# A change to a kernel

A Trainium2 kernel in raw Bass. Each change is traced through the code before it is run; then its result is given, and at the end why.

## The inputs

From the reference program:

~~~python
D_MODEL = 1024
BATCH = 1
SEQ = 256
DEPTH = 4
DEC_BATCH = 8
DEC_SEQ = 1
PAST_LEN = 1024
PAGE_SIZE = 128
N_MIXERS = 3
N_A = (DEPTH + 2) // 3
N_B = (DEPTH + 1) // 3
N_C = DEPTH // 3
EPS = 1e-6
F32 = jnp.float32
M_DINNER = 2 * D_MODEL
M_HEADDIM = 64
M_HEADS = M_DINNER // M_HEADDIM
M_GROUPS = 4
M_DSTATE = 128
M_CONV = 4
M_GN = M_GROUPS * M_DSTATE
M_CONV_DIM = M_DINNER + 2 * M_GN
M_PROJ = M_DINNER + M_CONV_DIM + M_HEADS
M_CHUNK = 128
N_HEADS = 16
HEAD_DIM = D_MODEL // N_HEADS
KV_HEADS = 4
HPG = N_HEADS // KV_HEADS
KV_DIM = KV_HEADS * HEAD_DIM
CMP_BLOCK = 32
CMP_STRIDE = 16
SEL_BLOCK = 64
SEL_TOPK = 16
WINDOW = 512
SEL_QBLK = 32
WIN_QBLK = 128
NSA_PROJ = N_HEADS * HEAD_DIM + 6 * KV_DIM + 3 * N_HEADS
SCALE = HEAD_DIM ** -0.5
REL_BUCKETS = 32
REL_MAX_DIST = 128
H_DK = 128
H_HEADS = D_MODEL // H_DK
H_DV = D_MODEL // H_HEADS
H_CHUNK = 32
MOE_GROUPS = 4
MOE_EPG = 4
MOE_EXPERTS = MOE_GROUPS * MOE_EPG
MOE_TOPK = 2
MOE_FF = 512
~~~

The reference program's inputs, by name, type and shape:

~~~text
x_prompt: float32 [1, 256, 1024]
x_sample: float32 [8, 1, 1024]
state_ssm: float32 [2, 8, 32, 64, 128]
state_conv: float32 [2, 8, 3, 3072]
cache_kv_cmp: float32 [1, 80, 128, 2, 4, 64]
cache_kv_sel: float32 [1, 80, 128, 2, 4, 64]
cache_kv_win: float32 [1, 8, 512, 2, 4, 64]
state_hgrn: float32 [1, 8, 8, 128, 128]
page_table: int32 [8, 8]
norm_g: float32 [4, 2, 1024]
rel_table: float32 [32, 16]
m_w_in: float32 [2, 1024, 5152]
m_conv_w: float32 [2, 4, 3072]
m_conv_b: float32 [2, 3072]
m_dt_bias: float32 [2, 32]
m_a_log: float32 [2, 32]
m_d: float32 [2, 32]
m_norm_g: float32 [2, 2048]
m_w_out: float32 [2, 2048, 1024]
n_w_in: float32 [1, 1024, 2608]
n_q_g: float32 [1, 64]
n_k_g: float32 [1, 3, 64]
n_cmp_pe: float32 [1, 2, 32, 64]
n_cmp_w1: float32 [1, 2, 2048, 64]
n_cmp_w2: float32 [1, 2, 64, 64]
n_w_out: float32 [1, 1024, 1024]
h_w_in: float32 [1, 1024, 4096]
h_lb: float32 [4, 1024]
h_norm_g: float32 [1, 128]
h_w_out: float32 [1, 1024, 1024]
moe_w_rg: float32 [4, 1024, 4]
moe_b_rg: float32 [4, 4]
moe_w_re: float32 [4, 1024, 16]
moe_b_re: float32 [4, 16]
moe_w1: float32 [4, 16, 1024, 512]
moe_w3: float32 [4, 16, 1024, 512]
moe_w2: float32 [4, 16, 512, 1024]
~~~

## The kernel

This version passes the check below. Parts that the changes do not touch are left out, as marked.

~~~python
import math
from contextlib import ExitStack, contextmanager
import numpy as np
import concourse.bass as bass
from concourse import mybir
ALU = mybir.AluOpType
ACT = mybir.ActivationFunctionType
AX = mybir.AxisListType
F32 = mybir.dt.float32
I32 = mybir.dt.int32
U32 = mybir.dt.uint32
D = 1024
# ... lines 13 to 35 left out
NE = 16
# ... lines 37 to 89 left out
    off, at = {}, 0
# ... lines 91 to 115 left out
    def one(self):
        self.n += self.step
        return self.sem, self.step
# ... lines 119 to 122 left out
    def at(self, k):
        return self.sem, self.start + k * self.step
# ... lines 125 to 132 left out
class Core:
# ... lines 134 to 139 left out
    def count(self, name, step=1):
        if name not in self.counts:
            self.counts[name] = Count(self.ctx.enter_context(self.nc.semaphore(name)), step)
        return self.counts[name]
    @contextmanager
    def own(self):
        def count(name, step=1, soft=False):
            if name not in self.owned:
                spare = self.spare.setdefault((step, soft), [])
                if spare:
                    c = spare.pop()
                else:
                    c = Count(self.ctx.enter_context(self.nc.semaphore(f"own_{self.made}")), step)
                    self.made += 1
                c.start, c.soft = c.n, soft
                self.owned[name] = c
            return self.owned[name]
# ... lines 157 to 172 left out
        self.core = core
# ... lines 174 to 208 left out
def build(nc, I, O):
    with ExitStack() as ctx:
        core = Core(nc, ctx)
        sb, count, bank = core.sb, core.count, core.bank
# ... lines 213 to 249 left out
        for layer in range(4):
# ... lines 251 to 255 left out
            elif layer == 1:
# ... lines 257 to 263 left out
        pe_done, act_done, dve_done = count("pe_done"), count("act_done"), count("dve_done")
# ... lines 265 to 273 left out
        def first_norm():
            with core.own() as owned, ExitStack() as st:
                x_in, consts_in = [owned(f"x_in{q}", 16) for q in range(4)], owned("consts_in", 16)
                sq, rs = sb("f_sq", [128, KT, T], ctx=st), sb("f_rs", [128, QT4], ctx=st)
                with core.block() as block:
# ... lines 279 to 289 left out
                    def _(act):
                        act.wait_ge(*dve_done.at(4))
                        nc.scalar.activation(rs[:, 0:1], eps[:, 0:1], ACT.Sqrt)
                        for c in range(KT):
                            act.wait_ge(*x_in[c // 2].at(1))
                            nc.scalar.activation(sq[:, c], xT[:, c], ACT.Square).then_inc(*act_done.one())
                        act.wait_ge(*pe_done.at(1))
                        nc.scalar.activation(rs[:], bank[0][:, 0:QT4], ACT.Sqrt, bias=eps[:, 0:1], scale=1.0 / D).then_inc(*act_done.one())
                    @block.tensor
                    def _(pe):
# ... lines 300 to 302 left out
                        for c in range(KT):
                            pe.wait_ge(*act_done.at(c + 1))
                            mm = sum_quarters(0, c, sq[:, c])
                        mm.then_inc(*pe_done.one())
                        keep_warm(ones, xT[:, 0], 2)
                        pe.wait_ge(*dve_done.at(6))
                        spread_quarters(rs[:]).then_inc(*pe_done.one())
                    @block.vector
                    def _(dve):
# ... lines 312 to 317 left out
                        dve.wait_ge(*act_done.at(KT + 1))
# ... lines 319 to 352 left out
        def turn_logits(lgT):
            for t, a in enumerate((T - 128, 0, 128)):
# ... lines 355 to 361 left out
        for layer in range(4):
# ... lines 363 to 367 left out
            elif layer == 1:
# ... lines 369 to 379 left out
def ssd_layer(env, count, j, layer):
    (nc, core, I, O, W, cst, par, xT, uT, eps, scratch, linker, ident, ones, w_dt) = (
        env[k] for k in ("nc", "core", "I", "O", "W", "cst", "par", "xT", "uT", "eps", "scratch", "linker", "ident", "ones", "w_dt"))
# ... lines 383 to 425 left out
    with ExitStack() as st:
# ... lines 427 to 461 left out
        with core.block() as block:
# ... lines 463 to 574 left out
            def _(pe):
                env["keep_warm"](ones, xT[:, 0], 1)
                def tile(p):
# ... lines 578 to 582 left out
                    elif 3 < p < ZED + 3:
                        pe.wait_ge(*tile_taken.at(p - 3))
                    elif p >= ZED + 3:
# ... lines 586 to 635 left out
                def states(u):
# ... lines 637 to 640 left out
                    elif u % 2:
# ... lines 642 to 729 left out
            def _(act):
# ... lines 731 to 832 left out
                for u in range(UNITS):
# ... lines 834 to 838 left out
                    elif u % 2 == 0:
                        zed_out(u // 2 - 1)
                    elif u >= 3:
# ... lines 842 to 1024 left out
def moe(env, layer):
    (nc, core, I, O, W, cst, par, xT, uT, eps, scratch, linker, ident, ones) = (
        env[k] for k in ("nc", "core", "I", "O", "W", "cst", "par", "xT", "uT", "eps", "scratch", "linker", "ident", "ones"))
    count, bank = core.count, core.bank
    pe_done, act_done, dve_done = (count(n) for n in ("pe_done", "act_done", "dve_done"))
    n = f"e{layer}_"
    TT = 3
    tok0 = (T - 128, 0, 128)
    PAIR = 2 * CAP
    PAIRS = NE // 2
    FOUR = 4
    with ExitStack() as st:
        def sb(name, shape, dt=F32):
            return core.sb(n + name, shape, dt, st)
        lg = sb("lg", [128, TT, 20])
        m4 = sb("m4", [128, TT, 4])
        ex = sb("ex", [128, TT, 5, 4])
        v = sb("v", [128, TT, 8])
        ahead = sb("ahead", [128, TT * 5, 4, 4])
        rank = sb("rank", [128, TT, 5, 4])
        top = sb("top", [128, TT * 5])
        comb = sb("comb", [128, TT, 16])
        taken = sb("taken", [128, TT + 1, NE])
        row = sb("row", [128, TT * NE])
        most = sb("most", [128, 1])
        crowded = sb("crowded", [1, 1], mybir.dt.int32)
        u_nat = sb("u_nat", [128, TT, EK, 128])
        to_row = sb("to_row", [128, 2, TT, 2, CAP])
        to_first = sb("to_first", [128, NE, NB])
        room = sb("room", [128, 6280])
        facing, dec_w = sb("facing", [128, 2, 2, CAP]), sb("dec_w", [128, NB])
# ... lines 1056 to 1062 stand in the diff
            r, turn = n % QUEUE, n // QUEUE
            if r < SLOTS:
                fill = first + SLOTS * turn + r
                s = fill % SLOTS
                return W.ring[:, s], W.full[s], W.free[s], 1, fill // SLOTS
            s = r - SLOTS
            return W.late[:, s], W.late_full[s // 2], W.late_free[s // 2], 2, FILLS * layer + turn
        def number(p, key):
            return PARTS_OF_PAIR * p + PART.index(key)
        def rows_of(p, key):
            buf = place(number(p, key))[0]
            return buf.rearrange("p (f c) -> p f c", c=D) if key[0] == "moe_w2" else buf.rearrange("p (k c) -> p k c", c=FF)
        def in_room(at, shape):
            size = math.prod(shape[1:])
            names = "abcd"[:len(shape) - 1]
            flat = room[0:shape[0], at:at + size]
            return flat.rearrange(f"p ({' '.join(names)}) -> p {' '.join(names)}", **dict(zip(names, shape[1:])))
        combT, combb = in_room(0, [16, T]), in_room(264, [128, NE, T])
        hs, sl = in_room(4488, [128, 4, T]), in_room(5544, [128, 2, T])
        d_comb = scratch("scr_comb", [16, T])
        w_row = in_room(0, [128, TT, 2, CAP])
        from_row = in_room(384, [PAIR, T])
        pos, base = sb("pos", [128, 2, NE]), sb("base", [128, TT, NE])
        held = sb("held", [128, 2, NE])
        spot, jump, bound = (sb(name, [128, 2, PAIRS]) for name in ("spot", "jump", "bound"))
        slot, weight = sb("slot", [128, TT, PAIRS]), sb("weight", [128, TT, PAIRS])
# ... lines 1089 to 1095 left out
        x_dec = u_nat[:, 0].rearrange("p k (e r) -> p k e r", e=NE)
        turns, slot_weight = in_room(0, [PAIR, 2, 128]), in_room(256, [PAIR, 2])
        yg_dec, yg_far = in_room(1672, [PAIR, D]), in_room(5256, [PAIR, D])
        def back_to(t):
            return turns[:, t - 1]
        def weight_in(t):
            return slot_weight[:, t - 1:t]
        GATE, UP, HT, SPARE, Y, X = 0, 1, 2, 3, (4, 5), (6, 7)
        DEC, TURN = (HT, SPARE), ((HT, SPARE), X, Y)
        def full_at(p, key):
            _, full, _, parts, fills = place(number(p, key))
            return full.sem, 16 * parts * (fills + 1)
        def full_in(g, p, key):
            _, full, _, parts, fills = place(number(p, key))
            return full.sem, g * (16 * parts * PARTS_OF_PAIR * FOUR // QUEUE) + 16 * parts * (fills + 1)
        def free_of(p, key):
            return place(number(p, key))[2].sem, 1
        h_filled, y_filled, comb_turned = count("h_filled"), count("y_filled"), count("comb_turned")
        silu_done, u_turned, u_copied = count("silu_done"), count("u_turned"), count("u_copied")
        h_used, weighted, y_used, combT_ready = count("h_used"), count("weighted"), count("y_used"), count("combT_ready")
        comb_spread = count("comb_spread", 16)
        gate_filled, up_filled, turned, down_filled = count("gate_filled"), count("up_filled"), count("turned"), count("down_filled")
        gathered, back_filled, weights_turned = count("gathered"), count("back_filled"), count("weights_turned")
        gate_ready, hT_ready, yg_ready, from_row_ready = count("gate_ready"), count("hT_ready"), count("yg_ready"), count("from_row_ready")
        hg_ready, xg_ready, x_added, w_row_ready = count("hg_ready"), count("xg_ready"), count("x_added"), count("w_row_ready")
# ... lines 1121 to 1127 stand in the diff
        dense_total = {h_filled: 4 * NE, y_filled: 8 * NE, comb_turned: 1, silu_done: 4 * NE, h_used: 4 * NE + 2, weighted: 4 * NE + 2,
                       y_used: 8 * NE + 4, combT_ready: 2, comb_spread: 32, u_turned: EK, u_copied: EK, comb_made: 6}
        gathered_total = {gate_filled: PAIRS, up_filled: PAIRS, turned: PAIRS, down_filled: 2 * PAIRS, gathered: 2 * PAIRS,
# ... lines 1131 to 1137 stand in the diff
            for c, total in (("x_squared", KT), ("x_norm_step", 4)):
                gathered_total[norms[0][c]] = dense_total[norms[1][c]] = total
        if layer == 3:
            for way, totals in zip(y_sent, (gathered_total, dense_total)):
                totals[way] = 16 * KT
        def store_y(act, sent, ended):
            for c in range(KT):
                act.wait_ge(*ended(c))
                act.dma_start(O["yT"][:, c], xT[:, c]).then_inc(*sent.one())
        def square_x(act, norm, b, ended):
            for c in range(KT):
                act.wait_ge(*ended(c))
                if c == 0:
                    nc.scalar.activation(x_rs[:, 0:1], eps[:, 0:1], ACT.Sqrt)
                nc.scalar.activation(x_sq[:, c], xT[:, c], ACT.Square).then_inc(*norm["x_squared"].one())
            act.wait_ge(*norm["x_norm_step"].at(1))
            nc.scalar.activation(x_rs[:], bank[b][:, 0:env["QT4"]], ACT.Sqrt, bias=eps[:, 0:1], scale=1.0 / D).then_inc(*norm["x_norm_step"].one())
        def sum_x(pe, norm, b):
            for c in range(KT):
                pe.wait_ge(*norm["x_squared"].at(c + 1))
                mm = env["sum_quarters"](b, c, x_sq[:, c])
            mm.then_inc(*norm["x_norm_step"].one())
            env["keep_warm"](ones, xT[:, 0], 2)
            pe.wait_ge(*norm["x_norm_step"].at(3))
            env["spread_quarters"](x_rs[:]).then_inc(*norm["x_norm_step"].one())
# ... lines 1163 to 1165 left out
        def only(norm, *names):
            return tuple(norm[name] for name in names) if layer < 3 else ()
        def stored(way):
            return (y_sent[way],) if layer == 3 else ()
        def leave(eng, totals, counts):
            for c in counts:
                eng.sem_inc(c.sem, totals[c])
        with core.block() as block:
            @block.sync
            def _(sp):
                assert W.sent == first + SLOTS, (W.sent, first)
                assert W.late_sent == [FILLS * layer + 1] * LATE, W.late_sent
                for n in range(QUEUE, PARTS_OF_PAIR * PAIRS):
# ... lines 1179 to 1184 left out
            def _(dve):
# ... lines 1186 to 1188 left out
                dve.wait_ge(*act_done.at(1))
# ... lines 1190 to 1211 left out
                dve.wait_ge(*pe_done.at(5))
                link(nc.vector.scalar_tensor_tensor(out=row[:], in0=taken[:, 0:TT].rearrange("p t e -> p (t e)"), scalar=-float(UNTAKEN),
                                                    in1=bank[0][:, 0:TT * NE], op0=ALU.mult, op1=ALU.add))
                first, second = slice(0, PAIRS), slice(PAIRS, NE)
# ... lines 1216 to 1220 left out
                def rows_to(p):
                    a = 0 if p == PAIRS - 1 else 1
                    nc.vector.tensor_tensor(to_row[:, p % 2, a:TT].rearrange("p t e r -> p t (e r)"),
                                            cst("slot_no").rearrange("p (o r) -> p o r", o=1).to_broadcast([128, TT - a, PAIR]),
                                            slot[:, a:TT, bass.ds(p, 1)].to_broadcast([128, TT - a, PAIR]), ALU.is_equal).then_inc(*to_row_ready.one())
# ... lines 1226 to 1228 left out
                    for mask, k in ((from_prompt, 0), (from_last, 1)):
                        bound = base[:, k].rearrange("p (e q) -> p e q", e=2)[:, :, bass.ds(p, 1)].to_broadcast([128, 2, CAP])
                        nc.vector.tensor_tensor(mask[:], numbers, bound, ALU.is_ge).then_inc(*to_row_ready.one())
                def face(p):
                    dve.wait_ge(*to_row_ready.now())
                    nc.vector.tensor_tensor(facing[:].rearrange("p t e r -> p t (e r)"), to_row[:, p % 2, 1:TT].rearrange("p t e r -> p t (e r)"),
                                            bound[:, :, bass.ds(p, 1)].to_broadcast([128, 2, PAIR]), ALU.mult).then_inc(*to_row_ready.one())
                def save_places():
                    dve.wait_ge(*pe_done.at(6))
# ... lines 1238 to 1269 left out
                def fill_first(h):
                    nc.vector.tensor_copy(xg[:, 4 * h:4 * h + 4], bank[X[h]][:].rearrange("p (k r) -> p k r", k=4)).then_inc(*xg_copied.one())
                    dve.wait_ge(*xg_copied.now())
                    add_decode(h, 0)
                def fill(p):
                    def spread(mask):
                        return mask[:].rearrange("p (o e) r -> p o (e r)", o=1).to_broadcast([128, 4, PAIR])
                    dve.wait_ge(*to_row_ready.now())
                    for h in range(2):
                        dve.wait_ge(*gathered.of(p, 2, 3 + h))
                        nc.vector.tensor_tensor(xg[:, 4 * h:4 * h + 4], bank[Y[h]][:].rearrange("p (k r) -> p k r", k=4), spread(from_prompt), ALU.mult) \
                            .then_inc(*xg_copied.one())
                    for h in range(2):
                        dve.wait_ge(*xg_copied.now())
                        nc.vector.tensor_copy(v[:, 0, 7:8], v[:, 0, 5:6])
                        nc.vector.copy_predicated(xg[:, 4 * h:4 * h + 4], spread(from_last), bank[X[h]][:].rearrange("p (k r) -> p k r", k=4)) \
                            .then_inc(*xg_copied.one())
                        dve.wait_ge(*xg_copied.now())
# ... lines 1288 to 1292 left out
                def combine(done):
                    link = linker(dve, done)
                    dve.wait_ge(*act_done.at(8))
# ... lines 1296 to 1303 left out
                def pair(p, last):
# ... lines 1305 to 1308 left out
                    dve.wait_ge(*up_filled.of(p, 1, 1))
                    dve.sem_inc(*free_of(p, ("moe_w3", 1, 1)))
                    dve.wait_ge(*gate_ready.of(p, 1, 1))
                    nc.vector.tensor_tensor(hg[:], sg[:], bank[UP][:], ALU.mult).then_inc(*hg_ready.one())
                    if not last:
                        fill(p)
                        dve.wait_ge(*weights_turned.of(p, 1, 1))
                        if p == 0:
                            nc.vector.tensor_copy(dec_w[:], bank[SPARE][:, 384 - NB:384]).then_inc(*dec_turned.one())
                        facing_slots = bank[SPARE][:, 0:2 * 128].rearrange("p (t i) -> p t i", t=2)
                        nc.vector.tensor_scalar(turns[:], facing_slots, 0.0, None, ALU.not_equal).then_inc(*from_row_ready.one())
                        nc.vector.tensor_reduce(slot_weight[:], facing_slots, AX.X, ALU.max).then_inc(*from_row_ready.one())
                        if p + 1 < PAIRS - 1:
                            face(p + 1)
                        for i, b in enumerate((GATE, UP, HT, SPARE)):
                            dve.wait_ge(*back_filled.at(4 * p + i + 1))
                            nc.vector.tensor_tensor(xT[:, 2 * i:2 * i + 2, 0:LP], xT[:, 2 * i:2 * i + 2, 0:LP], bank[b][:].rearrange("p (c t) -> p c t", c=2),
                                                    ALU.add).then_inc(*x_added.one())
                def add_last():
                    dve.wait_ge(*dec_made.at(1))
                    nc.vector.tensor_tensor(xT[:, :, LP:T], xT[:, :, LP:T], bank[X[0]][:, 0:KT * NB].rearrange("p (c b) -> p c b", c=KT), ALU.add) \
                        .then_inc(*dec_added.one())
                    dve.wait_ge(*dec_added.at(1))
                    for c in range(KT):
                        dve.wait_ge(*back_filled.at(4 * (PAIRS - 1) + c + 1))
                        nc.vector.tensor_tensor(xT[:, c], xT[:, c], bank[(GATE, UP, HT, SPARE)[c % 4]][:, 0:T], ALU.add).then_inc(*x_added.one())
                def gathered_program():
# ... lines 1336 to 1348 stand in the diff
                    face(0)
                    nc.vector.memset(collect[:], 0.0).then_inc(*dec_kept.one())
                    for p in range(PAIRS):
                        pair(p, p == PAIRS - 1)
                    leave(dve, dense_total, (h_used, weighted, y_used, combT_ready, comb_made, *only(norms[1], "x_norm_step")))
                def gathered_end():
                    add_last()
                    if layer < 3:
                        norm_x(dve, norms[0])
                def dense_program():
                    combine(comb_made)
                    dve.wait_ge(*comb_turned.at(1))
                    nc.vector.tensor_copy(combT[:, 0:256], bank[1][0:16, 128:384]).then_inc(*combT_ready.one())
                    nc.vector.tensor_copy(combT[:, 256:T], bank[1][0:16, 120:128]).then_inc(*combT_ready.one())
                    dve.wait_ge(*comb_spread.at(2))
                    for _ in range(2):
                        dve.sem_inc(*h_used.one())
                        dve.sem_inc(*weighted.one())
                    for _ in range(4):
                        dve.sem_inc(*y_used.one())
                    with dve.Fori(0, PAIRS // FOUR) as turn, weighted.each(turn, 8 * FOUR, PAIRS // FOUR), h_used.each(turn, 8 * FOUR, PAIRS // FOUR), \
                            y_used.each(turn, 16 * FOUR, PAIRS // FOUR):
                        for p, j in ((p, j) for p in range(FOUR) for j in range(2)):
                            cb = combb[:, bass.ds(turn * FOUR + (p + PAIRS * j), 1)].rearrange("p e t -> p (e t)")
                            for f in range(4):
# ... lines 1374 to 1383 left out
                    if layer < 3:
                        norm_x(dve, norms[1])
                    leave(dve, gathered_total, (hg_ready, xg_ready, x_added, w_row_ready, to_row_ready, comb_done, dec_added, dec_turned, dec_kept, xg_copied, *only(norms[0], "x_norm_step")))
                first_places()
                rows_to_first(first_rows)
                link(nc.vector.tensor_reduce(most[:], bank[0][:, TT * NE:(TT + 1) * NE], AX.X, ALU.max))
                link(nc.vector.tensor_scalar(crowded[:], most[0:1], CROWDED_FROM + 0.5, None, ALU.is_gt))
                mark["crowded"] = dve_done.now()
                save_places()
                dve.wait_ge(*mark["crowded"])
                is_crowded = dve.value_load(crowded[0:1, 0:1], min_val=0, max_val=1)
                usual, rare, end, after = (f"{n}dve_{way}" for way in ("usual", "rare", "end", "after"))
                dve.br_lt(is_crowded, 1, on_true=usual, on_false=rare)
                with nc.body(usual, valid_engines=[mybir.EngineType.DVE]):
                    gathered_program()
                    dve.br(end)
                with nc.body(rare, valid_engines=[mybir.EngineType.DVE]):
                    dense_program()
                    dve.addr_align(256, max_nops=0)
                    dve.br(after)
                with nc.body(end, valid_engines=[mybir.EngineType.DVE]):
                    gathered_end()
                    dve.br(after)
                nc.switch_bb(after)
            @block.tensor
# ... lines 1409 to 1415 stand in the diff
                pe.wait_ge(*mark["logits read"])
                for k in range(3):
                    nc.tensor.matmul(bank[1][:, 0:T], ones, uT[:, k], start=True, stop=True)
                pe.wait_ge(*mark["taken"])
                at = taken[:].rearrange("p t e -> p (t e)")
                nc.tensor.matmul(bank[0][:, 0:(TT + 1) * NE], cst("earlier"), at, start=True, stop=False)
                for d in range(1, TT + 1):
                    mm = nc.tensor.matmul(bank[0][:, d * NE:(TT + 1) * NE], ones, at[:, 0:(TT + 1 - d) * NE], start=False, stop=(d == TT))
                mm.then_inc(*pe_done.one())
                nc.tensor.matmul(bank[1][:, 0:2 * NE], ones, at[:, 0:2 * NE], start=True, stop=False, skip_group_check=True)
                nc.tensor.matmul(bank[1][:, NE:2 * NE], ones, at[:, 0:NE], start=False, stop=True, skip_group_check=True).then_inc(*pe_done.one())
                def gather_first(h):
                    for c in range(4):
                        for t in (1, 2):
                            mm = nc.tensor.matmul(bank[X[h]][:, PAIR * c:PAIR * c + PAIR], u_nat[:, t, 4 * h + c],
                                                  to_row[:, 1, t].rearrange("p e r -> p (e r)"), start=(t == 1), stop=(t == 2))
                    if c == 3:
                        mm.then_inc(*gathered.one())
                def gather(p, h):
                    for t, b in ((1, Y[h]), (2, X[h])):
                        for c in range(4):
                            mm = nc.tensor.transpose(bank[b][:, PAIR * c:PAIR * c + PAIR], u_nat[:, t, 4 * h + c],
                                                     to_row[:, p % 2, t].rearrange("p e r -> p (e r)"))
                    mm.then_inc(*gathered.one())
                def gather_decode(h):
# ... lines 1441 to 1447 stand in the diff
                        for name, b in (("moe_w1", GATE), ("moe_w3", UP)):
                            for j in range(2):
                                pe.wait_ge(*full_at(p, (name, h, j)))
                            if h == 0:
                                pe.wait_ge(*x_added.at(4 * p + (1 if b == GATE else 2)))
                            for k in range(EK // 2):
                                for j in range(2):
                                    key = (name, h, j)
                                    mm = nc.tensor.matmul(bank[b][CAP * j:CAP * j + CAP, :], xg[:, EK // 2 * h + k, CAP * j:CAP * j + CAP],
                                                          rows_of(p, key)[:, k], start=(h + k == 0), stop=(h == 1 and k == EK // 2 - 1))
                                    if k == EK // 2 - 1 and not (h == 1 and j == 1):
# ... lines 1459 to 1464 stand in the diff
                        for t in range(TT):
                            mm = nc.tensor.transpose(bank[SPARE][:, tok0[t]:tok0[t] + 128], w_row[:, t].rearrange("p e r -> p (e r)"), ident)
                    else:
                        pe.wait_ge(*to_row_ready.at(4 * p + 2))
                        if p == 0:
                            pe.wait_ge(*comb_done.at(6 + 16 + 3))
                            nc.tensor.transpose(bank[SPARE][:, 256:384], to_first[:].rearrange("p e r -> p (e r)"), ident)
                        for t in range(2):
                            mm = nc.tensor.transpose(bank[SPARE][:, 128 * t:128 * t + 128], facing[:, t].rearrange("p e r -> p (e r)"), ident)
                    mm.then_inc(*weights_turned.one())
                    if last:
                        pe.wait_ge(*dec_turned.at(1))
                        pe.wait_ge(*dec_sent.at(2 * (PAIRS - 1)))
                        for c in range(KT):
                            mm = nc.tensor.matmul(bank[X[0]][:, NB * c:NB * c + NB], collect[:, 128 * c:128 * c + 128], dec_w[:], start=True, stop=True)
                        mm.then_inc(*dec_made.one())
                    else:
                        pe.wait_ge(*to_row_ready.at(4 * p + 3))
                        if p:
                            pe.wait_ge(*yg_ready.at(6 * p))
                        gather(p + 1, 0)
                    pe.wait_ge(*hg_ready.of(p, 1, 1))
                    pe.wait_ge(*x_added.at(4 * p + 3))
                    for f in range(EF):
                        mm = nc.tensor.transpose(bank[HT][:, PAIR * f:PAIR * f + PAIR], hg[:, f:FF:EF], ident)
                    mm.then_inc(*turned.one())
# ... lines 1491 to 1503 left out
                    for f in range(2):
                        for c in range(2):
                            if f == 0 and not last:
                                pe.wait_ge(*xg_copied.of(p, 4, 3 + c))
                            down(f, c)
                    for j in range(2):
                        pe.wait_ge(*full_at(p, ("moe_w2", 1, j)))
                    for c in range(2):
                        for f in (2, 3):
                            mm = down(f, c)
                        mm.then_inc(*down_filled.one())
                    if not last:
                        pe.wait_ge(*from_row_ready.at(2 * p + 1))
                        for half in range(2):
                            for k, (t, rows) in enumerate(((1, yg), (2, yg_far))):
                                pe.wait_ge(*yg_ready.at(6 * p + 3 * half + k + 1))
                                for i in (2 * half, 2 * half + 1):
                                    pe.wait_ge(*x_added.at(4 * p + i + 1))
                                    for c in (2 * i, 2 * i + 1):
                                        o = LP * (c % 2) + 128 * (t - 1)
                                        mm = nc.tensor.transpose(bank[(GATE, UP, HT, SPARE)[i]][:, o:o + 128], rows[:, 128 * c:128 * c + 128], back_to(t))
                                    if k:
                                        mm.then_inc(*back_filled.one())
                        return
                    for c in range(KT):
                        if c % 4 == 0:
                            pe.wait_ge(*yg_ready.at(6 * p + 1 + c // 4))
                        if c == 0:
                            pe.wait_ge(*from_row_ready.at(2 * p + 1))
                        pe.wait_ge(*x_added.at(4 * p + c + 1))
# ... lines 1534 to 1542 stand in the diff
                    leave(pe, dense_total, (h_filled, y_filled, comb_turned, u_turned))
                    if layer < 3:
                        sum_x(pe, norms[0], 4)
                def dense_program():
                    pe.wait_ge(*comb_made.at(6))
                    pe.wait_ge(*act_done.at(7))
                    for t in range(TT):
                        mm = nc.tensor.transpose(bank[1][0:16, 128 * t:128 * t + 128], comb[:, t], ident)
                    mm.then_inc(*comb_turned.one())
                    for k in range(EK):
                        if k >= 4:
                            pe.wait_ge(*u_copied.at(k - 3))
                        for t in range(TT):
                            mm = nc.tensor.transpose(bank[4 + k % 4][:, tok0[t]:tok0[t] + 128], u_nat[:, t, k], ident)
                        mm.then_inc(*u_turned.one())
                    pe.wait_ge(*u_copied.at(EK))
                    with pe.Fori(0, PAIRS // FOUR) as turn, h_filled.each(turn, 8 * FOUR, PAIRS // FOUR), y_filled.each(turn, 16 * FOUR, PAIRS // FOUR):
                        for p, j in ((p, j) for p in range(FOUR) for j in range(2)):
                            if j == 0:
                                for key in PART:
                                    pe.wait_ge(*full_in(turn, p, key))
                            for f in range(4):
                                pe.wait_ge(*h_used.of(turn, 8 * FOUR, 8 * p + 4 * j + f + 1))
                                for name, b in (("moe_w1", 0), ("moe_w3", 2)):
                                    for k in range(EK):
                                        w = rows_of(p, (name, k // 4, j))
                                        mm = nc.tensor.matmul(bank[b + f % 2][:, 0:T], w[:, k % 4, f:FF:EF], uT[:, k],
                                                              start=(k == 0), stop=(k == EK - 1))
                                mm.then_inc(*h_filled.one())
                            pe.wait_ge(*h_used.of(turn, 8 * FOUR, 2 + 8 * p + 4 * j + 4))
                            for c in range(8):
                                pe.wait_ge(*y_used.of(turn, 16 * FOUR, 16 * p + 8 * j + c + 1))
                                for f in range(4):
                                    w = rows_of(p, ("moe_w2", f // 2, j))
                                    mm = nc.tensor.matmul(bank[4 + c % 4][:, 0:T], w[:, f % 2, 128 * c:128 * c + 128], hs[:, f],
                                                          start=(f == 0), stop=(f == 3))
# ... lines 1579 to 1589 stand in the diff
                usual, rare, after = f"{n}usual", f"{n}rare", f"{n}after"
                pe.br_lt(is_crowded, 1, on_true=usual, on_false=rare).branch_hint(ahead)
                with nc.body(rare, valid_engines=[mybir.EngineType.PE]):
                    dense_program()
                    pe.br(after)
                with nc.body(usual, valid_engines=[mybir.EngineType.PE]):
                    gathered_program()
                    pe.br(after)
                nc.switch_bb(after)
            @block.scalar
# ... lines 1600 to 1608 stand in the diff
                act.wait_ge(*mark["exponents"])
                nc.scalar.activation(ex[:], ex[:], ACT.Exp).then_inc(*act_done.one())
                def pair(p, last):
                    act.wait_ge(*gate_filled.of(p, 1, 1))
                    act.sem_inc(*free_of(p, ("moe_w1", 1, 1)))
                    if p:
                        act.wait_ge(*dec_sent.at(2 * p))
                    nc.scalar.activation(sg[:], bank[GATE][:], ACT.Silu).then_inc(*gate_ready.one())
                    if last:
                        act.wait_ge(*weights_turned.of(p, 1, 1))
                        nc.scalar.activation(from_row[:], bank[SPARE][:, 0:T], ACT.Copy).then_inc(*from_row_ready.one())
                    act.wait_ge(*turned.of(p, 1, 1))
                    nc.scalar.activation(hT[:], bank[HT][:].rearrange("p (f r) -> p f r", f=EF), ACT.Copy).then_inc(*hT_ready.one())
                    if last:
                        return
                    for c in range(2):
                        act.wait_ge(*down_filled.of(p, 2, c + 1))
                        if c == 1:
                            act.sem_inc(*free_of(p, ("moe_w2", 1, 1)))
                        half = slice(512 * c, 512 * c + 512)
                        act.wait_ge(*from_row_ready.at(2 * p + 2))
                        nc.scalar.activation(yg[:, half], bank[Y[c]][:], ACT.Copy, scale=weight_in(1)).then_inc(*yg_ready.one())
                        nc.scalar.activation(yg_far[:, half], bank[Y[c]][:], ACT.Copy, scale=weight_in(2)).then_inc(*yg_ready.one())
                        nc.scalar.activation(yg_dec[:, half], bank[Y[c]][:], ACT.Copy).then_inc(*yg_ready.one())
                    act.wait_ge(*yg_ready.now())
                    act.wait_ge(*dec_kept.at(3))
                    for j in range(2):
                        e = p + PAIRS * j
                        act.dma_start(collect[NB * e:NB * e + NB], yg_dec[CAP * j:CAP * j + NB]).then_inc(*dec_sent.one())
                def gathered_program():
                    for p in range(PAIRS):
                        pair(p, p == PAIRS - 1)
                    leave(act, dense_total, (silu_done, comb_spread, u_copied, *only(norms[1], "x_squared"), *stored(1)))
                def gathered_end():
                    for c in range(2):
                        act.wait_ge(*down_filled.of(PAIRS - 1, 2, c + 1))
                        if c == 1:
                            act.sem_inc(*free_of(PAIRS - 1, ("moe_w2", 1, 1)))
                        nc.scalar.activation(yg[:, 512 * c:512 * c + 512], bank[Y[c]][:], ACT.Copy).then_inc(*yg_ready.one())
                    if layer < 3:
                        square_x(act, norms[0], 4, lambda c: x_added.at(4 * PAIRS + c + 1))
                    else:
                        store_y(act, y_sent[0], lambda c: x_added.at(4 * PAIRS + c + 1))
                def dense_program():
# ... lines 1653 to 1659 left out
                    with act.Fori(0, PAIRS // FOUR) as turn, silu_done.each(turn, 8 * FOUR, PAIRS // FOUR):
# ... lines 1661 to 1673 left out
                    leave(act, gathered_total, (gate_ready, hT_ready, yg_ready, from_row_ready, dec_sent, *only(norms[0], "x_squared"), *stored(0)))
# ... lines 1675 to 1689 left out
        for c, total in (*dense_total.items(), *gathered_total.items()):
            assert c.n == c.start + total, (c.sem, c.n, c.start, total)
        W.used += SLOTS * FILLS
def nsa_layer(env, count):
    (nc, core, I, O, W, cst, par, xT, uT, eps, scratch, linker, ident, ones) = (
        env[k] for k in ("nc", "core", "I", "O", "W", "cst", "par", "xT", "uT", "eps", "scratch", "linker", "ident", "ones"))
    shared, bank = core.count, core.bank
    pe_done, act_done, dve_done = (shared(n) for n in ("pe_done", "act_done", "dve_done"))
# ... lines 1698 to 1718 left out
        count(n) for n in ("vrep_done", "kcp_done", "q_turned", "c_filled", "c_dve", "c_exped", "c_turned", "c_kept"))
    TILES = 20
    ORDER = (0, 2, 4, 6, 1, 3, 5, 7)
    NORMED = tuple(range(8)) + (12, 13, 16, 17)
# ... lines 1723 to 1725 left out
    with ExitStack() as layer:
# ... lines 1727 to 1751 left out
        with ExitStack() as st:
# ... lines 1753 to 1782 left out
            def load_pages(eng, cache, b, dst, loaded, cols, waits):
# ... lines 1784 to 1788 left out
                for k, v in enumerate(numbers):
# ... lines 1790 to 1803 left out
            def load_part(eng, n):
                b, half = seq_of(n), n // (2 * NB)
                cols = slice(256 * half, 256 * half + 256)
                if n < 4:
                    free = tile_taken.at(2 * (4 + n) + 3)
                elif n < 8:
                    free = cmp_filled.at(12 if n < 6 else 14)
                elif n in (20, 21):
                    free = part_used.at(n - 5)
                elif n in (22, 23):
# ... lines 1814 to 1831 left out
            with core.block() as block:
# ... lines 1833 to 1878 left out
                def _(dve):
# ... lines 1880 to 2015 left out
                    mark["turned"] = soft_dve.now()
# ... lines 2017 to 2066 left out
                def _(pe):
# ... lines 2068 to 2309 left out
                    pe.wait_ge(*mark["turned"])
# ... lines 2311 to 2322 left out
                def _(act):
# ... lines 2324 to 2338 left out
                    def half(k):
# ... lines 2340 to 2354 left out
                    for k in range(2 * NB):
                        half(k)
# ... lines 2357 to 2393 left out
        use_no = {name: q for q, name in enumerate(uses)}
# ... lines 2395 to 2608 left out
def hgrn_layer(env, count, layer):
    (nc, core, I, O, W, cst, par, xT, uT, eps, scratch, linker, ident, ones) = (
        env[k] for k in ("nc", "core", "I", "O", "W", "cst", "par", "xT", "uT", "eps", "scratch", "linker", "ident", "ones"))
# ... lines 2612 to 2638 left out
    with ExitStack() as st:
# ... lines 2640 to 2661 left out
        def od(half):
            return sbuf[:, half].rearrange("p h v -> p (h v)")
        with core.block() as block:
            @block.sync
            def _(sp):
                def load_state(b):
                    if b >= HBS + 2:
                        sp.wait_ge(*chunk_made.at(4))
                    elif b >= HBS:
# ... lines 2671 to 2715 left out
            def _(pe):
# ... lines 2717 to 2758 left out
                def chunks(c):
                    if c == 0:
                        pe.wait_ge(*kdn_copied.at(4))
                    elif c == 2:
# ... lines 2763 to 2774 left out
                def rows(j):
# ... lines 2776 to 2781 left out
                    for i, h in enumerate(range(4 * (j % 2), 4 * (j % 2) + 4)):
# ... lines 2783 to 2794 left out
                def read_states(half):
                    pe.wait_ge(*s_done.at(4 * half + 4))
                    if half:
                        pe.wait_ge(*od_copied.at(2))
                    for h in range(HH):
                        for r in range(4):
                            b = 4 * half + r
# ... lines 2802 to 2805 left out
                def turn_decode(half):
                    pe.wait_ge(*od_copied.at(2 * half + 2))
                    if half == 0:
                        pe.wait_ge(*o_kept.at(3))
                    for h in range(HH):
                        mm = nc.tensor.transpose(bank[TURNED[half][h // 4]][:, 128 * (h % 4):128 * (h % 4) + 128], od(half)[:, 128 * h:128 * h + 128], ident)
# ... lines 2812 to 2895 left out
            def _(act):
# ... lines 2897 to 2917 left out
                def copy_decode(half):
                    act.wait_ge(*s_read.at(4 * half + 4))
                    act.wait_ge(*state_out[half].at(1))
                    for k in range(2):
                        nc.scalar.copy(od(half)[:, 512 * k:512 * k + 512], bank[5 + k][:]).then_inc(*od_copied.one())
# ... lines 2923 to 2985 left out
                for half in range(2):
                    for k in range(2):
                        a = nc.scalar.copy(oT[:, 4 * k:4 * k + 4, LP + 4 * half:LP + 4 * half + 4],
                                           bank[TURNED[half][k]][:].rearrange("p (h r c) -> p h r c", h=4, r=4)[:, :, :, 0])
# ... lines 2990 to 3177 left out
def give_back(r):
# ... lines 3179 to 3192 left out
    return tuple(np.ascontiguousarray(o) for o in outs)
# ... lines 3194 to 3198 left out
    I = {k: nc.dram_tensor("in_" + k, a.shape, mybir.dt.from_np(a.dtype), kind="ExternalInput").ap() for k, a in arrays.items()}
# ... lines 3200 to 3203 left out
~~~

## The check

Each version is built for the chip and then run in the instruction-level simulator with its race detector on. The run must end, and the outputs must be finite and agree with the reference within bounds. A version can fail by a data race, a semaphore race, a deadlock, NaN or inf, wrong values, a read of memory that it has not written, or a refusal by the build. The simulator fills memory that was never written with NaN and refuses most reads of bytes that still belong to an earlier tile.

## Change 1, to the kernel above

~~~diff
--- before.py
+++ after.py
@@ -1056,7 +1056,7 @@
         def one(c):
             return v[:, :, c:c + 1]
         turned_logits = bank[1][:, 0:64 * TT].rearrange("p (t c) -> p t c", t=TT)
-        halves = tuple((t, h) for t in range(TT) for h in range(2))
+        halves = tuple((t, h) for h in range(2) for t in range(TT))
         mark = {}
         first = W.used
         def place(n):
@@ -1121,7 +1121,8 @@
         to_row_ready, first_rows, comb_done = count("to_row_ready"), count("first_rows"), count("comb_done")
         dec_made, dec_added = count("dec_made"), count("dec_added")
         dec_turned, dec_sent = count("dec_turned"), count("dec_sent", 16)
-        dec_gathered, dec_kept, xg_copied = count("dec_gathered"), count("dec_kept"), count("xg_copied")
+        dec_gathered = [count("dec_gathered"), count("dec_gathered_far")]
+        dec_kept, xg_copied = count("dec_kept"), count("xg_copied")
         comb_made = count("comb_made")
         y_sent = [count("out_sent", 16), count("misc_dma", 16)]
         norms = [{name: count(f"{name}_{way}") for name in ("x_squared", "x_norm_step")} for way in ("gathered", "dense")]
@@ -1131,7 +1132,7 @@
                           back_filled: 4 * (PAIRS - 1) + KT, weights_turned: PAIRS, gate_ready: PAIRS, hT_ready: PAIRS,
                           yg_ready: 6 * (PAIRS - 1) + 2, dec_made: 1, dec_added: 1, dec_turned: 1, dec_sent: 16 * 2 * (PAIRS - 1),
                           from_row_ready: 2 * (PAIRS - 1) + 1, hg_ready: PAIRS, xg_ready: 2 * PAIRS, x_added: 4 + 4 * (PAIRS - 1) + KT, w_row_ready: 1,
-                          to_row_ready: 2 + 4 * (PAIRS - 2) + 3, comb_done: 6 + 16 + 3, dec_kept: 3, xg_copied: 2 + 4 * (PAIRS - 1)}
+                          to_row_ready: 2 + 4 * (PAIRS - 2) + 3, comb_done: 6 + 16 + 3, dec_kept: 3, dec_gathered[1]: 1, xg_copied: 2 + 4 * (PAIRS - 1)}
         if layer < 3:
             x_sq = u_nat[:].rearrange("p t k i -> p (t k i)")[:, 0:KT * T].rearrange("p (k t) -> p k t", k=KT)
             x_rs = sb("x_rs", [128, env["QT4"]])
@@ -1336,13 +1337,17 @@
                     for _ in range(4):
                         dve.sem_inc(*x_added.one())
                     for h in range(2):
-                        dve.wait_ge(*dec_gathered.at(1 + h))
+                        dve.wait_ge(*dec_gathered[h].at(1))
                         nc.vector.tensor_copy(x_dec[:, 4 * h:4 * h + 4].rearrange("p k e r -> p k (e r)"),
                                               bank[DEC[h]][:].rearrange("p (k c) -> p k c", k=4)).then_inc(*dec_kept.one())
-                        dve.wait_ge(*dec_kept.at(1 + h))
-                        dve.wait_ge(*gathered.at(1 + h))
-                        fill_first(h)
+                        if h == 0:
+                            dve.wait_ge(*dec_kept.at(1))
+                            dve.wait_ge(*gathered.at(1))
+                            fill_first(0)
                     combine(comb_done)
+                    dve.wait_ge(*dec_kept.at(2))
+                    dve.wait_ge(*gathered.at(2))
+                    fill_first(1)
                     free_places(comb_done)
                     dve.wait_ge(*comb_done.now())
                     rows_to(0)
@@ -1409,7 +1414,7 @@
             def _(pe):
                 pe.addr_align(256, max_nops=8)
                 ahead = pe.mark_branch_hint_location()
-                for t, h in halves[2:]:
+                for t, h in (half for half in halves if half[0]):
                     for k in range(4):
                         mm = nc.tensor.transpose(bank[TURN[t][h]][:, 128 * k:128 * k + 128], uT[:, 4 * h + k, tok0[t]:tok0[t] + 128], ident)
                     mm.then_inc(*pe_done.one())
@@ -1441,7 +1446,7 @@
                     for c in range(4):
                         mm = nc.tensor.matmul(bank[DEC[h]][:, 128 * c:128 * c + 128], u_nat[:, 0, 4 * h + c], to_first[:].rearrange("p e r -> p (e r)"),
                                               start=True, stop=True)
-                    mm.then_inc(*dec_gathered.one())
+                    mm.then_inc(*dec_gathered[h].one())
                 def pair(p, last):
                     for h in range(2):
                         pe.wait_ge(*xg_ready.of(p, 2, h + 1))
@@ -1459,6 +1464,9 @@
                                         mm.then_inc(*free_of(p, key))
                             if h == 1:
                                 mm.then_inc(*(gate_filled if b == GATE else up_filled).one())
+                            elif p == 0 and b == GATE:
+                                pe.wait_ge(*act_done.at(7))
+                                gather_first(1)
                     pe.wait_ge(*x_added.at(4 * p + 4))
                     if last:
                         pe.wait_ge(*w_row_ready.at(1))
@@ -1534,9 +1542,10 @@
                         nc.tensor.matmul(bank[(GATE, UP, HT, SPARE)[c % 4]][:, 0:T], yg[:, 128 * c:128 * c + 128],
                                          from_row[:], start=True, stop=True).then_inc(*back_filled.one())
                 def gathered_program():
-                    pe.wait_ge(*act_done.at(7))
+                    pe.wait_ge(*act_done.at(4))
                     gather_first(0)
-                    gather_first(1)
+                    pe.wait_ge(*act_done.at(5))
+                    gather_decode(1)
                     for p in range(PAIRS - 1):
                         pair(p, False)
                     pair(PAIRS - 1, True)
@@ -1579,11 +1588,10 @@
                                 mm.then_inc(*y_filled.one())
                     if layer < 3:
                         sum_x(pe, norms[1], 1)
-                    leave(pe, gathered_total, (gate_filled, up_filled, turned, down_filled, gathered, back_filled, weights_turned, dec_made))
+                    leave(pe, gathered_total, (gate_filled, up_filled, turned, down_filled, gathered, back_filled, weights_turned, dec_made, dec_gathered[1]))
                 pe.wait_ge(*first_rows.at(1))
-                pe.wait_ge(*act_done.at(3))
-                for h in range(2):
-                    gather_decode(h)
+                pe.wait_ge(*act_done.at(2))
+                gather_decode(0)
                 pe.wait_ge(*first_rows.at(2))
                 pe.wait_ge(*mark["crowded"])
                 is_crowded = pe.value_load(crowded[0:1, 0:1], min_val=0, max_val=1)
@@ -1600,9 +1608,9 @@
             def _(act):
                 nc.scalar.activation(one(6), turned_logits[:, :, 32:33], ACT.Sqrt, bias=eps[:, 0:1], scale=1.0 / D).then_inc(*act_done.one())
                 act.wait_ge(*mark["roots"])
-                for q, (t, h) in enumerate(halves):
-                    if q >= 2:
-                        act.wait_ge(*pe_done.at(q - 1))
+                for t, h in halves:
+                    if t:
+                        act.wait_ge(*pe_done.at(2 * h + t))
                     nc.scalar.activation(u_nat[:, t].rearrange("t k (c i) -> t c i k", c=KT)[:, 4 * h:4 * h + 4],
                                          bank[TURN[t][h]][:].rearrange("t (c i k) -> t c i k", c=4, k=EK), ACT.Copy,
                                          scale=v[:, t, 5:6]).then_inc(*act_done.one())
~~~

### Trace

1. The hunks, in order.
- `halves`: order goes from (0,0),(0,1),(1,0),(1,1),(2,0),(2,1) to (0,0),(1,0),(2,0),(0,1),(1,1),(2,1).
- Counts: `dec_gathered` becomes a list of two semaphores; `dec_kept` and `xg_copied` are declared apart.
- `gathered_total` gains `dec_gathered[1]: 1`.
- DVE `gathered_program`: copy of bank 2 and then bank 3 to `x_dec`; `fill_first(1)` moves behind `combine(comb_done)`.
- PE turning loop: filter `half[0]` in place of `halves[2:]`; banks 6, 7, 4, 5.
- `gather_decode(h)` increments `dec_gathered[h]`.
- PE `pair`: `gather_first(1)` (bank 7) goes in after the GATE h=0 matmuls of pair 0, behind `act_done.at(7)`.
- PE `gathered_program`: `act_done.at(4)`, `gather_first(0)`, `act_done.at(5)`, `gather_decode(1)`.
- PE `leave` in the dense path gains `dec_gathered[1]`; ahead of the branch only `gather_decode(0)` remains, behind `act_done.at(2)`.
- ACT: wait becomes `pe_done.at(2 * h + t)` when t is not 0.

2. Counter values. ACT's square root gives act_done 1. The six copies then give (0,0)=2, (1,0)=3, (2,0)=4, (0,1)=5, (1,1)=6, (2,1)=7; the exponential gives 8, which is what `combine` still waits for. PE's filtered loop visits (1,0),(2,0),(1,1),(2,1), so pe_done is 1, 2, 3, 4. ACT waits for 2h+t: 1, 2, 3, 4 for the same halves. Each matches its bank: `TURN[1]` = X = (6,7), `TURN[2]` = Y = (4,5). The later pe_done 5 and 6 are unmoved. This closes.

3. Banks at the gathers. `gather_decode(0)` writes bank 2, which ACT reads for (0,0), done at act_done 2. `gather_first(0)` writes bank 6, read for (1,0), done at 3. `gather_decode(1)` writes bank 3, read for (0,1), done at 5. `gather_first(1)` writes bank 7, read for (1,1), done at 6 and covered by 7. All bank reuse is ordered.

4. SBUF operands of the gathers. Question: does half h of ACT write exactly the slices `u_nat[:, t, 4h + c]` that the gather of h reads? The ACT output is `u_nat[:, t].rearrange("t k (c i) -> t c i k", c=KT)[:, 4 * h:4 * h + 4]`. `u_nat` is [128, 3, EK, 128] and D = 1024, so EK = 8. The 128 inner columns are split as c=8 by i=16, and the slice 4h..4h+3 is taken on c, not on k. Half h=0 therefore writes columns 0..63 of every k in 0..7, and h=1 writes columns 64..127 of every k. The source agrees: bank `(c i k)` is 4·16·8 = 512 values, with k innermost.

5. The gather reads `u_nat[:, 0, 4 * h + c]`: all 128 columns of k = 4h+c. For h=0 it reads k=0..3, columns 0..127. Columns 64..127 of those k come only from ACT half (0,1), now act_done 5. The wait is `pe.wait_ge(*act_done.at(2))`. The former at(3) covered (0,0) and (0,1), both halves of t=0, which fits this layout. The index h names two different axes on the two sides.

6. Does another wait order ACT's (0,1) write before this read? PE also passes `mark["logits read"]`, `mark["taken"]` and `first_rows.at(1)`, all signals from DVE. The printed DVE waits before that point are `act_done.at(1)` and `pe_done.at(5)`. PE's own fifth increment follows its transposes and waits on `mark["taken"]`, none of which needs act_done 5. Some DVE lines there are left out, but the printed ones give no path. The wait for act_done 8 is in `combine`, later. ACT and PE have separate instruction streams that meet only through semaphores, as the Trainium skill's architecture page says, so the read and the write are unordered.

7. The same fault in `gather_first(0)`: behind `act_done.at(4)` it reads `u_nat[:, 1, 0..3]` and `u_nat[:, 2, 0..3]` over all 128 columns. Columns 64..127 come from (1,1) and (2,1), act_done 6 and 7. This is another unordered pair. `gather_decode(1)` waits for 5, and (0,0)=2 and (0,1)=5 are both done then, so it is covered. `gather_first(1)` waits for 7, also covered.

8. `x_dec` is `u_nat[:, 0]` under another view. DVE's h=0 copy writes k=0..3 of it after `dec_gathered[0]`, which reaches back only to act_done 2 by the printed waits. ACT's (0,1) copy writes columns 64..127 of the same k. That is a third unordered pair, write against write. DVE's second copy waits for `dec_gathered[1]`, hence act_done 5, and PE's read of k=4..7 is over by then.

9. Possible deadlock through the moved `fill_first(1)`. DVE does `fill_first(0)`, then `combine`, then waits for gathered 2. PE's pair 0, h=0, needs `xg_ready` 1, whose increment would be in the unprinted `add_decode`; it then runs GATE and `gather_first(1)`, which waits only for act_done 7. ACT reaches 7 from pe_done 4, already given. `combine` needs act_done 8, behind `mark["exponents"]`; that mark's setter is left out. PE's h=1 then waits for `xg_ready` 2, fed by `fill_first(1)` after gathered 2. No printed cycle appears. The initial four `x_added` increments precede the DVE loop, so the waits at 1 and 2 are met.

10. Balance. `dec_gathered[0]` rises once before the branch on either path. `dec_gathered[1]` rises once in the gathered path, and by `leave` with total 1 in the dense path. The final assertion matches start + 1.

11. How it shows. ACT's fourth copy handles 512 elements per partition and can well be finished before DVE's long chain to `first_rows` 1, so the values may be right in a particular timing. If it were late, PE would read bytes not yet written by this block. The missing ordering exists on every schedule, and a race detector sees it even if the values are right. First met: `gather_decode(0)` against ACT's (0,1) copy, ahead of `gather_first(0)`. The forecast is a data race on `u_nat`, with a read of unwritten bytes as the less likely face of the same fault.

Verdict before the run: it fails with a data race (chance of passing: 4 in 100).

### Result

The version failed with a data race.

~~~text
RaceCondition: Single-core race (core 0)
READ(e0_u_nat) without proper synchronization with prior op WRITE(e0_u_nat) which is Activation instruction #371, but this READ is only synchronized with Activation instructions through #368.
Prior Instruction I-5935 : ACT Activation out=[dt.float32@e0_u_nat_set+64:[[3072, 128], [1, 64], [128, 8]]] in=[dt.float32@bank3_set:[[512, 128], [1, 512]], 0, dt.float32@e0_v_set+5:[[24, 128], [1, 1]], 0] func=ActivationFunctionType.Copy  update:S[act_done]++1
Current Instruction I-3627 :  PE Matmult wait:S[act_done]>=11 out=[dt.float32@bank2_set:[[512, 128], [1, 128]]] in=[dt.float32@e0_to_first_set:[[128, 128], [1, 128]], dt.float32@e0_u_nat_set:[[3072, 128], [1, 128]]] start_tensor_calc=True stop_tensor_calc=True tile_size=(128, 128) tile_position=(0, 0) 
~~~

## Trying a fix

Step 5 found it: PE's `gather_decode(0)` reads `u_nat[:, 0, 0]`, 128 columns, while ACT #371 writes columns from 64 on (offset `+64`). PE's `act_done>=11` is `at(2)`, reaching only #368. Steps 7 and 8 name the sibling faults. The waits must count both halves: 5 before decode, 7 before `gather_first(0)`.

~~~diff
--- before.py
+++ after.py
@@ -1543,5 +1543,5 @@
                                          from_row[:], start=True, stop=True).then_inc(*back_filled.one())
                 def gathered_program():
-                    pe.wait_ge(*act_done.at(4))
+                    pe.wait_ge(*act_done.at(7))
                     gather_first(0)
                     pe.wait_ge(*act_done.at(5))
@@ -1591,5 +1591,5 @@
                     leave(pe, gathered_total, (gate_filled, up_filled, turned, down_filled, gathered, back_filled, weights_turned, dec_made, dec_gathered[1]))
                 pe.wait_ge(*first_rows.at(1))
-                pe.wait_ge(*act_done.at(2))
+                pe.wait_ge(*act_done.at(5))
                 gather_decode(0)
                 pe.wait_ge(*first_rows.at(2))
~~~

Count 5 covers both copies of t=0, and 7 covers those of t=1 and 2. The `x_dec` write follows through `dec_gathered[0]`. ACT reaches these counts from `pe_done` 1 to 4, already given, so the longer waits close no printed cycle, and no total changes. The remaining risk is a fault that the race hid in the moved `fill_first(1)`: left-out lines of `combine` or `add_decode` might depend on the old order. That seems unlikely. Chance of passing: 86 in 100.

The patched version passed the check.

The run confirms that raising the two waits to 5 and 7 is enough; nothing ran on a chip. The patch cures the fault at each printed site with exactly the counts that the h-first order needs. It gives up the early gathers: `gather_decode(0)` now waits for 5 where the kernel before the change waited for 3. The waits for 5 and 7 that follow, ahead of `gather_decode(1)` and `gather_first(1)`, become redundant. Neither raised wait was tested alone.

## Why change 1 failed

A wait must reach the last ACT copy that wrote any column read. The rule comes from the printed views and the message: half h of a copy covers half of the columns in all eight k, while a gather takes four k over all columns, so every gather needs both halves of its t. Before the change, the t-first order with `at(3)` and `at(7)` supplied that.

A chip is exposed too: the engines run in parallel and only semaphores order them, so PE may read old columns. Whether it does in a given run depends on timing.

The trace in hindsight. The forecast was right, and steps 4 and 5 decided it. One detail of step 1 is false: it lists the banks of PE's turning loop as 6, 7, 4, 5, which is the old order. The new order (1,0), (2,0), (1,1), (2,1), which step 2 has right, visits banks 6, 4, 7, 5. The verdict does not rest on it.

Step 6 leaned on DVE lines left out; the message settles it, since PE was synchronized only through #368. Step 9 rested on unprinted `add_decode` and the setter of `mark["exponents"]`; the patched version keeps the moved `fill_first(1)` and passes, which settles its doubt for the simulator. The extra pairs of steps 7 and 8 were never reported on their own. The patched version has neither: `at(7)` precedes `gather_first(0)`, and `dec_gathered[0]` now implies act_done 5.

To carry over. When a change reorders half-tile copies or lowers a counter wait, compare which axis the producer's half index slices with the one the consumer's slices, and set the wait to the last copy touching any column read.
